# A change to a kernel

A Trainium2 kernel in raw Bass. Each change is traced through the code before it is run; then its result is given, and at the end why.

## The inputs

From the reference program:

~~~python
D_MODEL = 1024
BATCH = 1
SEQ = 512
DEPTH = 1
CTX_LEN = 256
GRID_W = 64
RET_W = D_MODEL // 2
RET_HEADS = 4
RET_HEAD_DIM = RET_W // RET_HEADS
FOURIER_W = D_MODEL - RET_W
FOURIER_GROUPS = 4
FOURIER_GROUP_DIM = FOURIER_W // FOURIER_GROUPS
MIX_W = RET_W + FOURIER_W
IN_W = 4 * RET_W + FOURIER_W
D_FF = ((8 * D_MODEL // 3 + 127) // 128) * 128
CONV_WIDTH = 3
CHUNK = 128
ROPE_BASE = 10000.0
NORM_EPS = 1e-6
N_MOD = 6
CONV_WIDTH_2 = D_MODEL // 2
CONV_KERNEL = 31
N_HEADS = 8
HEAD_DIM = 64
ATT_WIDTH = N_HEADS * HEAD_DIM
N_BRANCH = 2
D_FF_2 = -(-8 * D_MODEL // (3 * 256)) * 256
IN_COLS = 2 * CONV_WIDTH_2 + 3 * ATT_WIDTH + N_BRANCH * D_MODEL
Q_BLOCK = 128
EPS = 1e-6
_drawn_inputs = setup_inputs
def setup_inputs(seed=0):
    out = dict(first_inputs(seed))
    for name, value in second_inputs(seed + 1).items():
        if name != "x":
            out[name + "_2"] = value
    return out
def setup_inputs(seed=0):
    import zlib
    import numpy as np
    out = dict(_drawn_inputs(seed))
    spreads = {}
    factors = {'conv_b': 5.012,
     'pre_mix_g_2': 5.974,
     'post_mix_g_2': 6.766,
     'pre_ffn_g_2': 16.84,
     'post_ffn_g_2': 29.122,
     'conv_b_2': 8.0,
     'conv_ln_g_2': 29.369,
     'conv_ln_b_2': 28.141}
    for name, (base, spread) in spreads.items():
        noise = np.random.default_rng([zlib.crc32(name.encode()), seed]).standard_normal(out[name].shape)
        drawn = base * np.exp(spread * noise) if base else spread * noise
        out[name] = __import__('jax').numpy.asarray(drawn.astype(out[name].dtype))
    for name, factor in factors.items():
        out[name] = (out[name] * factor).astype(out[name].dtype)
    return out
~~~

## The kernel

This version passes the check below. Parts that the changes do not touch are left out, as marked.

~~~python
from contextlib import ExitStack
import numpy as np
import concourse.bass as bass
from concourse import mybir
P = 128
D, L, LC = 1024, 512, 256
KT = D // P
TT, TC = L // P, LC // P
HEADS, HD = 4, 128
RET = HEADS * HD
GROUPS = 4
FF = ((8 * D // 3 + 127) // 128) * 128
FT = FF // P
ROW = 64
NH2, HD2 = 8, 64
CW = 512
CT = CW // P
TAPS = 31
EPS = 1e-6
CH = 2048
NEG = -1e30
C_Q, C_KV, C_F, C_DFT, C_G = 0, 2, 6, 9, (8, 10)
C_OUT = 11
C_UP = 15
C_DOWN = C_UP + FT
C_U = C_DOWN + 12
C_K2, C_V2, C_Q2, C_GATES = C_U + 4, C_U + 6, C_U + 8, C_U + 10
C_MERGE = C_GATES + 8
# ... lines 29 to 35 stand in the diff
STEPS_UP = 24
STEPS_DOWN = STEPS_UP + FT
STEPS_U = STEPS_DOWN + 22
STEPS = KT * ADA_GROUPS
# ... lines 40 to 52 left out
B_O = B_MERGE + 16
B_UP2 = B_O + KT
B_DOWN2 = B_UP2 + 2 * FT
SHIFT_AT, SCALE_AT, GATE_AT = {1: 8, 2: 32, 3: 56}, {1: 16, 2: 40, 3: 64}, {0: 0, 1: 24, 2: 48, 3: 72}
PAIRS = 2 * NH2
SP_W = 11 * P
GATE_ORDER = (*range(12), "mean", 12, 13, "var", 14, 15)
# ... lines 60 to 62 left out
SLOTS = 3
Y_BANKS = {0: (0, 1, 2, 3), 1: (2, 3, 0, 1), 2: (0, 1, 2, 3), 3: (2, 3, 0, 1)}
U_BANKS = (0, 2, 4, 2)
BAND = L + (TT - 1) * P
# ... lines 67 to 73 stand in the diff
    stack = ExitStack()
    with stack:
        KB = 1024
        base = [(nc.sbuf_base + 31) // 32 * 32]
        def fix(name, shape, dt=F):
            size = int(np.prod(shape[1:])) * 4
            t = nc.alloc_sbuf_tensor_at(name, shape, dt, offset=base[0])
            base[0] += (size + 31) // 32 * 32
            return t
        def over(name, shape, at, dt=F):
            return nc.alloc_sbuf_tensor_at(name, shape, dt, offset=int(at))
        vec = fix("vec", [P, NV])
        ones = fix("ones", [P, P])
# ... lines 87 to 89 left out
        scratch = fix("scratch", [P, 2, L])
        ACC_AT = base[0]
        ada_acc = fix("ada_acc", [P, ADA_W])
        sxx, lift = fix("sxx", [P, P]), fix("lift", [P, 4])
        yroot, xroot, xsum = rstd[:, 0:P], rstd[:, P:2 * P], rstd[:, 2 * P:3 * P]
        quarter = fix("quarter", [P, ADA_GROUPS * 32])
        selT = fix("selT", [P, 32])
# ... lines 97 to 103 stand in the diff
        zeta = fix("zeta", [P, 2, HEADS, TC])
        base[0] = (base[0] + 1023) // 1024 * 1024
        xT = fix("xT", [P, KT, L])
        H0 = base[0]
        hH, hL = fix("hH", [P, KT, L], R), fix("hL", [P, KT, L], R)
        W_AT = base[0]
        raw, WH = fix("raw", [P, SLOTS, CH]), fix("WH", [P, SLOTS, CH], R)
        WL = over("WL", [P, SLOTS, CH], W_AT, R)
        HALF_AT = base[0]
        ada_half = fix("ada_half", [P, 2, ADA_W])
        U = base[0]
# ... lines 115 to 122 left out
        csq = over("csq", [P, 2, LC], U + 74 * KB)
# ... lines 124 to 127 left out
        csd_in = over("csd_in", [P, 256], U + 98.5 * KB)
        ctxT = over("ctxT", [P, KT, LC], U + 76 * KB)
        vcH, vcL = over("vcH", [P, TC, 256], U + 80 * KB, R), over("vcL", [P, TC, 256], U + 82 * KB, R)
        csil_pair = over("csil_pair", [P, KT, 32], U + 95.5 * KB)
        csqacc = over("csqacc", [P, LC], U + 96.5 * KB)
        crstd = over("crstd", [P, LC], U + 97.5 * KB)
        ropeT = over("ropeT", [P, 2, L], U + 84 * KB)
        bandT = over("bandT", [P, BAND], U + 88 * KB)
        posT = over("posT", [P, L], U + 91.5 * KB)
        csdH, csdL = over("csdH", [P, 256], U + 93.5 * KB, R), over("csdL", [P, 256], U + 94.5 * KB, R)
        decay = (over("decay0", [P, BAND], U + 96 * KB), over("decay1", [P, BAND], U + 56 * KB))
        sqacc = over("sqacc", [P, L], U + 99.5 * KB)
# ... lines 140 to 150 left out
        GH, GL = over("GH", [P, FT, L], U, R), over("GL", [P, FT, L], U + 44 * KB, R)
# ... lines 152 to 160 left out
        spH = over("spH", [P, 2, SP_W], U + 78 * KB, R)
        spL = over("spL", [P, 2, SP_W], U + 89 * KB, R)
# ... lines 163 to 168 stand in the diff
        odd_sq, last_xy, sums = [], [], []
        for m, at in enumerate((U + 88 * KB, U + 88 * KB, U + 16 * KB, U + 88 * KB)):
            odd_sq.append(over(f"odd_sq{m}", [P, 2, L], at))
            last_xy.append(over(f"last_xy{m}", [P, L], at + 4 * KB))
            sums.append(over(f"sums{m}", [P, 3, L], at + 6 * KB))
        assert U + 101.5 * KB <= nc.sbuf_usable_end, (U, nc.sbuf_usable_end)
        bank = [stack.enter_context(nc.psum_tensor(f"bank{i}", [P, 512], F)) for i in range(8)]
# ... lines 176 to 186 left out
        def v(name, i, n=1):
            return vec[:, VAT[name] + i:VAT[name] + i + n]
# ... lines 189 to 207 left out
        class Chain:
# ... lines 209 to 216 left out
            def link(self, ins):
                self.need(self.mark(ins))
        @block.sync
        def _(sp):
            sp.dma_start(vec[:, :], vecs).then_inc(s.vec_in, 16)
            for half in range(2):
                ks = slice(half * KT // 2, (half + 1) * KT // 2)
                sp.dma_start(xT[:, ks, :], x_t[:, ks, :]).then_inc(x_in[half], 16)
            sp.dma_start(raw[:, 0, :], weights[0]).then_inc(raw_in[0], 16)
            sp.dma_start(selT[:, :], sel).then_inc(s.sel_in, 16)
            for i in range(ADA_FIRST):
# ... lines 228 to 258 stand in the diff
            for a in range(STEPS):
# ... lines 260 to 265 stand in the diff
            own = Chain(act, s.act_own)
            def split_hi(c, width=CH):
                slot = c % SLOTS
                act.wait_ge(raw_in[slot], 16 * (c // SLOTS) + 16)
                A(WH[:, slot, 0:width], raw[:, slot, 0:width], ACT.Copy).then_inc(s.hi_done, 1)
            def norm_hi(m, tmp, hi, width, mul_s, done_s, shift):
                for k in range(KT):
                    act.wait_ge(mul_s, m * KT + k + 1)
                    A(hi[:, k, :], tmp[:, k % 4, 0:width], ACT.Identity, bias=shift(k)).then_inc(done_s, 1)
# ... lines 275 to 277 left out
            def pin_ln_exp():
                act.preload_act_table_set("natural_log_exp_and_others")
            act.wait_ge(s.vec_in, 16)
            act.wait_ge(s.const_set, 1)
# ... lines 282 to 285 left out
            pin_ln_exp()
            for k in range(KT):
# ... lines 288 to 297 stand in the diff
                if c < KT:
                    act.wait_ge(s.mod0_sum, c + 1)
# ... lines 300 to 307 left out
            A(WH[:, 1, 0:CH // 2], raw[:, 1, 0:CH // 2], ACT.Copy).then_inc(s.hi_half, 1)
            A(WH[:, 1, CH // 2:CH], raw[:, 1, CH // 2:CH], ACT.Copy).then_inc(s.hi_done, 1)
# ... lines 310 to 318 stand in the diff
                for n in range(2):
                    act.wait_ge(s.mm_done, done(c, n, of))
                    if first + p:
                        act.wait_ge(s.rope_sum, first + 2 * p + n - 1)
                    A(swapped[0:64, n, :], bank[bank0 + n][64:128, :], ACT.Copy)
                    A(swapped[64:128, n, :], bank[bank0 + n][0:64, :], ACT.Copy).then_inc(s.rope_swap, 1)
                for n in range(2):
                    act.wait_ge(s.rope_sum, first + 2 * p + n + 1)
# ... lines 327 to 331 left out
            def decays(h):
                act.wait_ge(s.decay_arg, h + 1)
# ... lines 334 to 350 stand in the diff
                    split_hi(C_KV + 2 * p + 1)
                rope_pair(p, 6, kH, C_KV + 2 * p, 4, HEADS)
                split_hi(C_KV + 2 * p + 2)
# ... lines 354 to 362 left out
                act.wait_ge(s.mm_done, done(C_KV + 2 * p + 1, 2, 3))
                A(vcH[:, :, :], bank[2][:, :].rearrange("p (t e) -> p t e", t=2), ACT.Copy).then_inc(s.vc_hi, 1)
            def token_decays(h):
# ... lines 366 to 372 stand in the diff
            def o_square(h):
                act.wait_ge(s.o_sum, h + 1)
                A(scratch[:, 1, :], oT[:, h, :], ACT.Square).then_inc(s.osq_ready, 1)
# ... lines 376 to 466 left out
            def out_phase(m, c0):
                pin_ln_exp()
                split_hi(c0 + 1)
                for p in range(4):
# ... lines 471 to 473 left out
                    if p == 3:
                        split_hi(c0 + 5)
                    out_squares(m, 2 * p + 1, done(c0 + p, 1, 2))
            def down_phase(m, c0):
                pin_ln_exp()
# ... lines 479 to 488 stand in the diff
                act.wait_ge(s.ystat_done, m + 1)
                inverse_root(yroot, bank[4][:, 0:P], 1.0 / D, s.root_ready)
            def next_norm(m, c0):
                y_root(m - 1)
# ... lines 493 to 530 left out
            for c0, ready in ((C_K2, s.k2_hi), (C_V2, None), (C_Q2, s.q2_hi)):
                for i in range(4):
# ... lines 533 to 540 left out
                    else:
                        A(q2H[:, i, :], bank[i][:, :], ACT.Copy, scale=HD2 ** -0.5).then_inc(ready, 1)
            pin_ln_exp()
            def gate_copy(i):
                act.wait_ge(s.mm_done, gate_done(i))
                A(gate_buf(i), bank[6 + GATE_ORDER.index(i) % 2][:, :], ACT.Copy).then_inc(s.gate_out, 1)
            def softplus(p):
                w = P * (p % 4 + 1)
                for e in range(2):
# ... lines 550 to 561 stand in the diff
                for e in range(2):
                    act.wait_ge(s.sp_sum, 2 * p + e + 1)
                    if p % 4 and p > 4:
                        act.wait_ge(s.arg_done, 8 * (p // 4))
                    A(spH[:, e, at:at + w], spF[:, e, 0:w], ACT.Copy).then_inc(s.sp_hi, 1)
# ... lines 567 to 573 left out
            for j in range(-1, PAIRS):
# ... lines 575 to 578 left out
                if j == 13:
                    for k in range(CT):
                        act.wait_ge(s.ln_center, k + 1)
                        A(lnsq[:, k, :], cacc[:, k, :], ACT.Square).then_inc(s.lnsq_ready, 1)
# ... lines 583 to 588 left out
                if j >= 11:
                    gate_copy(j - 1)
# ... lines 591 to 597 stand in the diff
            act.preload_act_table(ACT.Silu)
            act.wait_ge(s.ln_mul, CT)
            for k in range(CT):
                A(cacc[:, k, :], cacc[:, k, :], ACT.Silu, scale=v("lng", k), bias=v("lnb", k)).then_inc(s.c_silu, 1)
# ... lines 602 to 622 left out
            for t in range(FT):
                j = t % 2
                if t:
                    split_hi(C_UP2 + t + 2)
                act.wait_ge(s.mm_done, done(C_UP2 + t, 0, 2))
                if t >= 2:
                    act.wait_ge(s.bank_free, B_UP2 + 2 * t - 2)
# ... lines 630 to 637 stand in the diff
            TT_, TS, STT = V.tensor_tensor, V.tensor_scalar, V.scalar_tensor_tensor
            own = Chain(dve, s.dve_own)
            def split_lo(c, width=CH):
                slot = c % SLOTS
                dve.wait_ge(s.hi_done, c + 1)
                TT_(WL[:, slot, 0:width], raw[:, slot, 0:width], WH[:, slot, 0:width], sub).then_inc(s.lo_done, 1)
            def split_lo_parts(c, lead):
                slot = c % SLOTS
                dve.wait_ge(s.hi_done, c + 1)
                for q in range(4):
                    at = slice(CH // 4 * q, CH // 4 * (q + 1))
# ... lines 649 to 679 left out
            def modulation(summed, a, b):
                mod_n[0] += 1
                dve.wait_ge(s.mod_summed, summed)
                bias = v("b_ada", 16 + a, b - a) if b <= 32 else v("b_ada2", a - 32, b - a)
                TT_(mod[:, a:b], bank[7][:, a:b], bias, add).then_inc(s.mod_read, 1)
                dve.wait_ge(s.mod_read, mod_n[0])
            def norm_lo(m, tmp, src, width, hi, lo, shift, gain, mul_s, hi_s, lo_s, root=rstd):
                for k in range(KT + 2):
# ... lines 688 to 692 left out
                    if k >= 2:
                        q = k - 2
                        dve.wait_ge(hi_s, m * KT + q + 1)
# ... lines 696 to 709 stand in the diff
                STT(hL[:, k, :], tmp0[:, k % 4, :], mod0[:, k, 0:1], hH[:, k, :], add, sub).then_inc(s.h_lo, 1)
            dve.wait_ge(s.xroot_ready, 1)
            for c in range(KT):
                dve.wait_ge(s.mod0_done, c + 1)
                turned = bank[2 + c % 2]
                TS(mod0[:, c, :], turned[:, 0:2], v("b_ada", c), None, add)
                TS(gm[:, :, c], turned[:, 2:4], bscale[:, c:c + 1], v("g0", c), add, mult).then_inc(s.gm0_ready, 1)
# ... lines 717 to 719 left out
                STT(tmp0[:, c % 4, :], xT[:, c, :], gm[:, 0, c:c + 1], rstd[:, :], mult, mult).then_inc(s.norm_mul, 1)
# ... lines 721 to 724 left out
            V.tensor_copy(sxx[:, :], bank[4][:, 0:P]).then_inc(s.sxx_ready, 1)
            dve.wait_ge(s.hi_half, 1)
            TT_(WL[:, 1, 0:CH // 2], raw[:, 1, 0:CH // 2], WH[:, 1, 0:CH // 2], sub).then_inc(s.lo_half, 1)
# ... lines 728 to 740 stand in the diff
                    TT_(summed[:, n, :], bank[bank0 + n][:, :], ropeT[:, 0, :], mult)
                    own.link(TT_(swapped[:, n, :], swapped[:, n, :], ropeT[:, 1, :], mult))
                    TT_(summed[:, n, :], summed[:, n, :], swapped[:, n, :], add).then_inc(s.rope_sum, 1)
                    if n == 0:
                        ada_steps(steps)
                for n in range(2):
                    dve.wait_ge(s.rope_hi, first + 2 * p + n + 1)
# ... lines 748 to 758 left out
            split_lo(2)
            rope_pair(0, 0, qH, qL, C_Q, 2, 0)
# ... lines 761 to 767 stand in the diff
            split_lo(3)
            rope_pair(1, 2, qH, qL, C_Q + 1, 2, 0)
# ... lines 770 to 773 left out
            TT_(csdL[:, :], csd_in[:, :], csdH[:, :], sub).then_inc(s.csd_lo, 1)
            for p in range(2):
# ... lines 776 to 783 left out
                for tt in range(TC):
# ... lines 785 to 787 left out
                    for d in range(2):
                        for h in range(2):
                            ins = TS(kctmp[:, d, P * h:P * h + P], bank[4 + tt][:, P * h:P * h + P],
                                     zeta[:, d, 2 * p + h, tt:tt + 1], None, mult)
                    ins.then_inc(s.kc_scaled, 1)
                    dve.wait_ge(s.kc_hi, 2 * p + tt + 1)
# ... lines 794 to 800 stand in the diff
                    V.tensor_copy(vF[:, 2 * n:2 * n + 2, 256 * p:256 * p + 256],
# ... lines 802 to 992 left out
            def down_phase(m, c0, free0, after):
                post_gain(m)
# ... lines 995 to 1008 stand in the diff
            out_phase(0, C_OUT, B_OUT, C_UP, (2, 1, 1, 0))
            assert ada_next[0] == STEPS_UP, ada_next
            for t in range(FT):
# ... lines 1012 to 1100 left out
            for j in range(-1, PAIRS):
# ... lines 1102 to 1121 left out
                if j == 11:
                    assert conv_n[0] == TAPS * CT
# ... lines 1124 to 1130 stand in the diff
            head_pair(3)
            for k in range(CT):
                dve.wait_ge(s.c_hi, k + 1)
                TT_(cL[:, k, :], cacc[:, k, :], cH[:, k, :], sub).then_inc(s.c_lo, 1)
            for p in range(4):
                if p < 3:
                    split_lo(C_MERGE + p + 2)
                for x in range(2):
                    n = 2 * p + x
                    dve.wait_ge(s.mm_done, done(C_MERGE + p, x, 2))
# ... lines 1141 to 1143 left out
                    TT_(scratch[:, 0, :], gate_buf(n), bank[2 * x][:, :], mult)
                    TT_(scratch[:, 1, :], gate_buf(8 + n), bank[2 * x + 1][:, :], mult).then_inc(s.bank_free, 2)
                    dve.wait_ge(s.bank_free, B_MERGE + 2 * (n + 1))
                    TT_(scratch[:, 0, :], scratch[:, 0, :], scratch[:, 1, :], add).then_inc(s.mix_sum, 1)
# ... lines 1148 to 1163 stand in the diff
            def mm3(o, lh, ll, rh, rl, start, stop, skip=False):
                mm(o, lh, rh, start=start, stop=False, skip_group_check=skip)
                mm(o, lh, rl, start=False, stop=False, skip_group_check=skip)
                return mm(o, ll, rh, start=False, stop=stop, skip_group_check=skip)
            def have(c):
                pe.wait_ge(s.lo_done, c + 1)
            def wblock(c, k, a, b):
                slot = c % SLOTS
                return WH[:, slot, 256 * k + a:256 * k + b], WL[:, slot, 256 * k + a:256 * k + b]
            def project(o, c, n, src_h, src_l, ks, start=True, stop=True, ready=None):
                for x, (kb, k) in enumerate(ks):
                    if ready is not None:
                        pe.wait_ge(ready[0], ready[1] + x + 1)
                    wh, wl = wblock(c, kb, P * n, P * n + P)
# ... lines 1178 to 1213 left out
            for c in range(ADA_FIRST + 2):
                if c < ADA_FIRST:
                    pe.wait_ge(adaf_in[c], 16)
                    for k in range(KT):
                        q = 32 * (k % 4)
                        ins = mm(bank[6 + c % 2][q:q + 32, 0:256], csil_pair[:, k, :], adaf[:, c, 256 * k:256 * k + 256],
# ... lines 1220 to 1227 stand in the diff
                    have(0)
                for n in range(2):
                    if c >= 2:
                        k = c - 2
                        pe.wait_ge(s.h_lo, k + 1)
                        wh, wl = wblock(0, k, P * n, P * n + P)
# ... lines 1234 to 1239 left out
            for k in range(KT):
                if k == 4:
                    have(1)
                for n in range(2):
                    wh, wl = wblock(1, k, P * n, P * n + P)
                    ins = mm3(bank[2 + n][:, :], wh, wl, hH[:, k, :], hL[:, k, :], k == 0, k == KT - 1)
# ... lines 1246 to 1254 stand in the diff
                for n in range(2):
                    if p:
                        pe.wait_ge(s.rope_sum, HEADS + n + 1)
                    project(bank[6 + n][:, :], c, n, hH, hL, ALL).then_inc(s.mm_done, step(n, 4))
                def states(q):
                    pe.wait_ge(s.kc_lo, 2 * q + 2)
                    pe.wait_ge(s.vc_lo, q + 1)
                    for d in range(2):
                        for h in range(2):
                            at = slice(P * (2 * d + h), P * (2 * d + h) + P)
# ... lines 1265 to 1412 left out
            def late_stats(m):
                pe.wait_ge(s.yy_ready, (m + 1) * KT)
                token_sums(4, odd_sq[m][:, 0, :], False, True).then_inc(s.ystat_done, 1)
                if m < 3:
                    pe.wait_ge(s.zz_ready, (m + 1) * KT)
# ... lines 1418 to 1424 stand in the diff
                    pe.wait_ge(s.xroot_ready, m + 2)
                    spread(5, xroot).then_inc(s.x_spread, 1)
            def lead(c, banks, at):
                have(c + 1)
                for k in range(KT):
                    pe.wait_ge(s.h_hi, at + k + 1)
                    for j in range(2):
                        for x in range(2):
                            wh, wl = wblock(c + j, k, P * x, P * x + P)
# ... lines 1434 to 1437 left out
                    for j in range(2):
                        for x in range(2):
                            wh, wl = wblock(c + j, k, P * x, P * x + P)
# ... lines 1441 to 1477 left out
            def down_phase(m, c0, free0, tiles_before):
                for p in range(4):
                    for j in range(3):
                        c = c0 + 3 * p + j
                        have(c)
                        ks = [(k, 8 * j + k) for k in range(min(8, FT - 8 * j))]
                        for n in range(2):
                            t = 2 * p + n
                            o = bank[Y_BANKS[m][t % 4]][:, :]
                            if j == 0:
                                free(free0 + t)
                            last = j == 2 and t == KT - 1
                            if last:
                                project(o, c, n, GH, GL, ks[:-1], False, False)
                                early_stats(m)
                            ins = project(o, c, n, GH, GL, ks[-1:] if last else ks, j == 0, j == 2,
                                          ready=(s.ffn_lo, tiles_before + 8 * j) if p == 0 and n == 0 else None)
                            if j == 2:
                                ins.then_inc(s.mm_done, step(n, 2))
                            elif n == 1:
                                ins.then_inc(s.mm_done, 16)
                        if m == 1 and 3 * p + j == 3:
                            mod_sum(5, 1)
                late_stats(m)
# ... lines 1502 to 1549 left out
            def gate_half():
# ... lines 1551 to 1559 left out
                if part:
                    ins.then_inc(s.mm_done, step(i % 2, 2))
                    if i in (11, 13):
# ... lines 1563 to 1569 stand in the diff
                if p == 0:
                    pe.wait_ge(s.bank_free, B_Q2 + 2)
                elif p == 1:
                    pe.wait_ge(s.bank_free, B_MERGE)
# ... lines 1574 to 1620 left out
            for p in range(4):
                have(C_MERGE + p)
                for x, y in ((0, 1), (1, 1), (0, 0), (1, 0)) if p == 0 else ((0, 1), (0, 0), (1, 1), (1, 0)):
# ... lines 1624 to 1629 left out
                    if y == 0:
                        ins.then_inc(s.mm_done, step(x, 2))
            out_phase(2, C_O, B_O, mgH, mgL, (s.mix_lo, KT))
            pe.wait_ge(s.bank_free, B_UP2)
            lead(C_UP2, (0, 2), 3 * KT)
            third(C_UP2 + 2, 4, 2)
            for t in range(3, FT):
                have(C_UP2 + t)
# ... lines 1638 to 1644 stand in the diff
def col(i, width=P):
    return slice(i * width, (i + 1) * width)
def weight_stream(w_in, w_out, w_up, w_down, w_in2, w_conv, w_att, w_o, w_ffn_in, w_ffn_out, dft):
    out = np.zeros((N_CHUNKS, P, CH), np.float32)
    def put(c, w, cols, at=0):
        t = tiles(w, cols)
        out[c, :, at:at + t.shape[1] * 256] = t.reshape(P, -1)
# ... lines 1652 to 1658 left out
    for p in range(4):
        put(C_OUT + p, w_out, [col(p, 256)])
        put(C_MERGE + p, w_conv, [col(p, 256)])
        put(C_MERGE + p, w_att, [col(p, 256)], CH // 2)
        put(C_O + p, w_o, [col(p, 256)])
        put(C_U + p, w_in2, [col(p), col(4 + p)])
# ... lines 1665 to 1671 stand in the diff
    for p in range(2):
        put(C_Q2 + p, w_in2, [col(4 + p, 256)])
        put(C_K2 + p, w_in2, [col(6 + p, 256)])
# ... lines 1675 to 1678 left out
def tables():
# ... lines 1680 to 1685 left out
    rope = np.stack([np.concatenate([cos, cos]), np.concatenate([-sin, sin])], 1).astype(f32)
    band = (np.arange(BAND)[None, :] - np.arange(P)[:, None] - (TT - 1) * P).astype(f32)
    pos = np.broadcast_to(np.arange(1, L + 1, dtype=f32), (P, L)).copy()
    e = np.outer(np.arange(P), np.arange(P)) % P * (2 * np.pi / P)
    csd = (np.concatenate([np.cos(e), np.sin(e)], 1) / 256.0).astype(f32)
# ... lines 1691 to 1695 left out
    masks = np.stack([np.eye(P), np.where(key >= query, NEG, 0.0), np.where(key >= query, -1.0, 0.0),
                      -np.ones((P, P))], 1).astype(f32)
    return rope, band, pos, csd, dft, masks
def kernel(x, c, ctx, c_ctx, w_ada, b_ada, g_mix_pre, g_mix_post, g_ffn_pre, g_ffn_post, w_in,
# ... lines 1700 to 1708 left out
    rope, band, pos, csd, dft, masks = tables()
    decays = np.concatenate([np.asarray(ret_decay_fwd)[0], np.asarray(ret_decay_bwd)[0]])
    m = np.arange(LC, dtype=np.float32).reshape(TC, P).T
    vecs = np.concatenate(
# ... lines 1713 to 1718 left out
    ada = np.stack([tiles(np.asarray(w_ada)[0], [col(i), col(KT + i)]).reshape(P, CH) for i in range(ADA_FIRST)])
    later = np.concatenate([np.asarray(w_ada)[0][:, 2 * D:], np.asarray(ada_w_2)[0]], axis=1)
    ada_later = later.reshape(KT, P, ADA_GROUPS, ADA_W).transpose(2, 0, 1, 3).reshape(STEPS, P, ADA_W)
    arrays = {"weights": stream, "ada": ada, "ada_later": ada_later, "x_t": feature_major(x, L), "ctx_t": feature_major(ctx, LC),
              "vecs": vecs, "rope": rope, "band": band, "pos": pos, "csd": csd, "masks": masks,
              "sel": np.tile(np.eye(32, dtype=np.float32), (4, 1))}
# ... lines 1725 to 1731 stand in the diff
~~~

## The check

Each version is built for the chip and then run in the instruction-level simulator with its race detector on. The run must end, and the outputs must be finite and agree with the reference within bounds. A version can fail by a data race, a semaphore race, a deadlock, NaN or inf, wrong values, a read of memory that it has not written, or a refusal by the build. The simulator fills memory that was never written with NaN and refuses most reads of bytes that still belong to an earlier tile. The race detector takes semaphore waits and drains, with what follows from them, as order. Queue order serves between TensorE's matmuls and transposes, except in the row-tile case below; on another engine it does not order a compute instruction's write after an earlier compute instruction's read, whatever the distance. It also counts as data races, when nothing orders them, two engines on one PSUM bank and 32-partition quadrant, reads included; two matmuls from different row tiles of one tiling mode into one bank and quadrant; and two Pool instructions in which different Q7 cores both read or both write the same 16 partitions, the cores being counted from each operand's start partition. A wait on an engine's compute instruction covers its earlier compute instructions. Most reads of SBUF or PSUM bytes last written under another tensor's name are refused, padding included.

## Change 1, to the kernel above

~~~diff
--- before.py
+++ after.py
@@ -29,7 +29,7 @@
 C_O = C_MERGE + 4
 C_UP2 = C_O + 4
 C_DOWN2 = C_UP2 + FT
-N_CHUNKS = C_DOWN2 + 12
+N_CHUNKS = C_DOWN2 + FT // 2
 ADA_FIRST = 8
 ADA_W = 1024
 ADA_GROUPS = 10
@@ -67,7 +67,7 @@
 HALF, FOLD = L // 2, L // 2 + 2
 DFT_W = 4 * FOLD
 MIX_ORDER = (4, 0, 5, 1, 6, 7, 2, 3)
-def build(nc, weights, ada, ada_later, x_t, ctx_t, vecs, rope, band, pos, csd, masks, sel, out):
+def build(nc, weights, ada, ada_later, x_t, ctx_t, vecs, rope, band, pos, csd, masks, sel, x_rows, gain_row, out):
     F, R = mybir.dt.float32, mybir.dt.float32r
     ALU, ACT = mybir.AluOpType, mybir.ActivationFunctionType
     mult, add, sub = ALU.mult, ALU.add, ALU.subtract
@@ -97,7 +97,8 @@
         mod0 = fix("mod0", [P, 16, 2])
         mod = fix("mod", [P, KT * ADA_GROUPS])
         gm = fix("gm", [P, 2, KT])
-        gp = fix("gp", [P, KT])
+        gp, gp3, gpT = fix("gp", [P, KT]), fix("gp3", [P, 32]), fix("gpT", [P, 32])
+        ysum, ybias, yscale = fix("ysum", [P, 2 * TT]), fix("ybias", [P, TT]), fix("yscale", [P, TT])
         bscale = fix("bscale", [P, KT])
         lg = fix("lg", [P, 3, 2 * HEADS])
         eps = fix("eps", [P, 1])
@@ -163,6 +164,8 @@
         mgH, mgL = over("mgH", [P, KT, L], H0 + 16 * KB, R), over("mgL", [P, KT, L], U + 78 * KB, R)
         atF = over("atF", [P, 2, L], HALF_AT)
         sptmp, spF = scratch, over("spF", [P, 2, L], ACC_AT)
+        xB, gpB = over("xB", [P, 4, L], HALF_AT), over("gpB", [P, D], ACC_AT)
+        x_tok, y_tok = over("x_tok", [P, TT, D], H0), over("y_tok", [P, TT, D], H0 + 16 * KB)
         mask_in = over("mask_in", [P, 4, P], U + 16 * KB)
         lnsq = over("lnsq", [P, CT, L], U)
         cH, cL = over("cH", [P, CT, L], U, R), over("cL", [P, CT, L], U + 8 * KB, R)
@@ -228,31 +231,33 @@
                 sp.dma_start(adaf[:, i, :], ada[i]).then_inc(adaf_in[i], 16)
             sp.dma_start(raw[:, 1, :], weights[1]).then_inc(raw_in[1], 16)
             sp.dma_start(ctxT[:, :, :], ctx_t).then_inc(s.ctx_in, 16)
-            sp.dma_start(ropeT[:, :, :], rope).then_inc(s.rope_in, 16)
-            sp.dma_start(csd_in[:, :], csd).then_inc(s.csd_in, 16)
+            sp.dma_start(ropeT[:, :, :], rope).then_inc(s.tables_in, 16)
+            sp.dma_start(csd_in[:, :], csd).then_inc(s.tables_in, 16)
             def load_chunk(c):
                 if c >= SLOTS:
                     sp.wait_ge(s.mm_done, 16 * (c - SLOTS + 1))
                 sp.dma_start(raw[:, c % SLOTS, :], weights[c]).then_inc(raw_in[c % SLOTS], 16)
             load_chunk(2)
-            sp.dma_start(bandT[:, :], band).then_inc(s.band_in, 16)
-            sp.dma_start(posT[:, :], pos).then_inc(s.pos_in, 16)
+            sp.dma_start(bandT[:, :], band).then_inc(s.places_in, 16)
+            sp.dma_start(posT[:, :], pos).then_inc(s.places_in, 16)
             for c in range(3, C_U + 5):
                 load_chunk(c)
             sp.dma_start(mask_in[:, :, :], masks).then_inc(s.mask_in, 16)
             for c in range(C_U + 5, N_CHUNKS):
                 load_chunk(c)
-            for k in range(KT):
-                sp.wait_ge(s.x_new, 3 * KT + k + 1)
-                sp.dma_start(out[:, k, :], xT[:, k, :]).then_inc(s.out_done, 16)
-            sp.wait_ge(s.out_done, 16 * KT)
+            for i in range(2 * TT):
+                sp.wait_ge(s.x_new, 3 * KT + i + 1)
+                at = slice(CW * (i % 2), CW * (i % 2) + CW)
+                sp.dma_start(out[P * (i // 2):P * (i // 2) + P, at], x_tok[:, i // 2, at]).then_inc(s.out_done, 16)
+            sp.wait_ge(s.out_done, 16 * 2 * TT)
         @block.gpsimd
         def _(pool):
             nc.gpsimd.memset(csil_pair[:, :, :], 0.0).then_inc(s.const_set, 1)
             nc.gpsimd.memset(eps[:, :], EPS).then_inc(s.const_set, 1)
             nc.gpsimd.memset(ones[:, :], 1.0).then_inc(s.const_set, 1)
             nc.gpsimd.memset(lift[:, :], 0.0).then_inc(s.const_set, 1)
-            pool.wait_ge(s.const_set, 4)
+            nc.gpsimd.memset(gp3[:, :], 0.0).then_inc(s.const_set, 1)
+            pool.wait_ge(s.const_set, 5)
             for q in range(4):
                 nc.gpsimd.memset(lift[32 * q:32 * q + 1, q:q + 1], 1.0).then_inc(s.const_set, 1)
             pool.wait_ge(s.mod0_sum, ADA_FIRST)
@@ -260,6 +265,22 @@
                 if a >= 2:
                     pool.wait_ge(s.ada_read, a - 1)
                 pool.dma_start(ada_half[:, a % 2, :], ada_later[a]).then_inc(ada_in[a % 2], 16)
+            pool.wait_ge(s.turned, 1)
+            for q in range(4):
+                pool.dma_start(gain_row.rearrange("(k q j) -> q k j", q=4, j=32)[q], gpT[32 * q:32 * q + KT, :])\
+                    .then_inc(s.rows_out, 16)
+            pool.wait_ge(s.rows_out, 64)
+            pool.dma_start(gpB[:, :], gain_row.partition_broadcast(P)).then_inc(s.rows_in, 16)
+            for k in range(KT):
+                pool.wait_ge(s.turned, k + 2)
+                blocks = xB[:, k % 4, :].rearrange("p (b j) -> p b j", j=32)
+                for q in range(4):
+                    at = slice(P * k + 32 * q, P * k + 32 * q + 32)
+                    pool.dma_start(x_rows[:, at].rearrange("(b i) j -> i b j", i=32), blocks[32 * q:32 * q + 32, :, :])\
+                        .then_inc(s.rows_out, 16)
+                pool.wait_ge(s.rows_out, 64 * (k + 2))
+            pool.wait_ge(s.mm_done, 16 * C_DOWN2)
+            pool.dma_start(x_tok[:, :, :], x_rows.rearrange("(t p) c -> p t c", p=P)).then_inc(s.rows_in, 16)
         @block.scalar
         def _(act):
             A = nc.scalar.activation
@@ -288,10 +309,10 @@
                 if k % 4 == 0:
                     act.wait_ge(x_in[k // 4], 16)
                 if k >= 3:
-                    act.wait_ge(s.xsq0_used, k - 2)
-                A(scratch[:, k % 2, :] if k else sqacc[:, :], xT[:, k, :], ACT.Square).then_inc(s.xsq0_ready, 1)
+                    act.wait_ge(s.sq_used, k - 2)
+                A(scratch[:, k % 2, :] if k else sqacc[:, :], xT[:, k, :], ACT.Square).then_inc(s.sq_ready, 1)
             split_hi(0)
-            act.wait_ge(s.xstat_done, 1)
+            act.wait_ge(s.stat_done, 1)
             act.wait_ge(s.const_set, 2)
             inverse_root(rstd[:, :], bank[5][:, :], 1.0 / D, s.xroot_ready)
             for c in range(KT + 1):
@@ -310,9 +331,9 @@
             act.wait_ge(s.ctx_in, 16)
             for k in range(KT):
                 if k >= 3:
-                    act.wait_ge(s.csq_used, k - 2)
-                A(csq[:, k % 2, :] if k else csqacc[:, :], ctxT[:, k, :], ACT.Square).then_inc(s.csq_ready, 1)
-            act.wait_ge(s.lg_abs, 1)
+                    act.wait_ge(s.sq_used, KT - 1 + k - 2)
+                A(csq[:, k % 2, :] if k else csqacc[:, :], ctxT[:, k, :], ACT.Square).then_inc(s.sq_ready, 1)
+            act.wait_ge(s.lg_step, 1)
             own.link(A(lg[:, 1, :], lg[:, 1, :], ACT.Exp))
             A(lg[:, 1, :], lg[:, 1, :], ACT.Ln, bias=1.0).then_inc(s.lg_ln, 1)
             def rope_pair(p, bank0, dst, c, of, first):
@@ -334,17 +355,17 @@
                 A(decay[h % 2][:, :], decay[h % 2][:, :], ACT.Exp).then_inc(s.decay_ready, 1)
             split_hi(2)
             rope_pair(0, 0, qH, C_Q, 2, 0)
-            act.wait_ge(s.cstat_done, 1)
+            act.wait_ge(s.stat_done, 2)
             inverse_root(crstd[:, :], bank[4][:, 0:LC], 1.0 / D, s.croot_ready)
             norm_hi(0, tmpc, hcH, LC, s.cnorm_mul, s.hc_hi, lambda k: mod0[:, k, 1:2])
             split_hi(3)
             rope_pair(1, 2, qH, C_Q + 1, 2, 0)
-            act.wait_ge(s.lg_ready, 1)
+            act.wait_ge(s.lg_step, 2)
             for d in range(2):
                 for h in range(HEADS):
                     A(zeta[:, d, h, :], v("mpos", d * TC, TC), ACT.Exp,
                       scale=lg[:, 0, d * HEADS + h:d * HEADS + h + 1]).then_inc(s.zeta_exp, 1)
-            act.wait_ge(s.csd_in, 16)
+            act.wait_ge(s.tables_in, 32)
             A(csdH[:, :], csd_in[:, :], ACT.Copy).then_inc(s.csd_hi, 1)
             for p in range(2):
                 if p:
@@ -366,7 +387,7 @@
                 if h:
                     act.wait_ge(s.cross_read, h)
                 else:
-                    act.wait_ge(s.pos_in, 16)
+                    act.wait_ge(s.places_in, 32)
                 A(xi[:, 0, :], posT[:, :], ACT.Exp, scale=lg[:, 0, h:h + 1]).then_inc(s.xi_ready, 1)
                 A(xi[:, 1, :], posT[:, :], ACT.Exp, scale=lg[:, 1, HEADS + h:HEADS + h + 1],
                   bias=lg[:, 2, HEADS + h:HEADS + h + 1]).then_inc(s.xi_ready, 1)
@@ -479,10 +500,10 @@
                 for p in range(4):
                     for j in range(3):
                         q = 3 * p + j
-                        if q < (11 if m == 1 else 10):
+                        if q < 11:
                             split_hi(c0 + q + 2)
                     out_squares(m, 2 * p, done(c0 + 3 * p + 2, 0, 2))
-                    if m == 1 and p == 3:
+                    if p == 3:
                         split_hi(c0 + 13)
                     out_squares(m, 2 * p + 1, done(c0 + 3 * p + 2, 1, 2))
             def y_root(m):
@@ -550,12 +571,12 @@
                     act.wait_ge(s.z_done, 2 * p + e + 1)
                     if p:
                         act.wait_ge(s.sp_sum, 2 * p + e - 1)
-                    A(sptmp[:, e, 0:w], bank[2 * (p % 2) + e][:, 0:w], ACT.Abs).then_inc(s.sp_abs, 1)
+                    A(sptmp[:, e, 0:w], bank[2 * (p % 2) + e][:, 0:w], ACT.Abs).then_inc(s.sp_step, 1)
                 for e in range(2):
-                    act.wait_ge(s.sp_abs, 2 * p + e + 1)
-                    A(sptmp[:, e, 0:w], sptmp[:, e, 0:w], ACT.Exp, scale=-1.0).then_inc(s.sp_exp, 1)
+                    act.wait_ge(s.sp_step, 4 * p + e + 1)
+                    A(sptmp[:, e, 0:w], sptmp[:, e, 0:w], ACT.Exp, scale=-1.0).then_inc(s.sp_step, 1)
                 for e in range(2):
-                    act.wait_ge(s.sp_exp, 2 * p + e + 1)
+                    act.wait_ge(s.sp_step, 4 * p + e + 3)
                     A(sptmp[:, e, 0:w], sptmp[:, e, 0:w], ACT.Ln, bias=1.0).then_inc(s.sp_ln, 1)
             def softplus_hi(p):
                 w, at = P * (p % 4 + 1), sp_at(p)
@@ -591,7 +612,7 @@
                 if j >= 0:
                     weigh(j)
                 if j == 14:
-                    act.wait_ge(s.lnvar_done, 1)
+                    act.wait_ge(s.lnstat_done, 2)
                     inverse_root(rstd[:, :], bank[7][:, :], 1.0 / CW, s.lnroot_ready)
                 if j in GATE_HI_AT:
                     split_hi(C_GATES + GATE_HI_AT.index(j) + 1)
@@ -630,8 +651,18 @@
                 A(tA[:, j, :], bank[2 * (t % 3)][:, :], ACT.Silu).then_inc(s.ffn_silu, 1)
                 act.wait_ge(s.bank_free, B_UP2 + 2 * t + 2)
                 A(GH[:, t, :], tB[:, j, :], ACT.Copy).then_inc(s.ffn_hi, 1)
-            down_phase(3, C_DOWN2)
-            y_root(3)
+            pin_ln_exp()
+            for q in range(FT // 2 - 2):
+                split_hi(C_DOWN2 + q + 2)
+            for i in range(2 * TT):
+                t, half = divmod(i, 2)
+                act.wait_ge(s.y_done, i + 1)
+                A(scratch[:, half, :], bank[i][:, :], ACT.Square, accum_out=ysum[:, i:i + 1]).then_inc(s.yy_ready, 1)
+                if half:
+                    act.wait_ge(s.yy_ready, 3 * KT + i + 1)
+                    act.wait_ge(s.y_scaled, 3 * KT + 3 * t + 1)
+                    own.link(A(yscale[:, t:t + 1], ysum[:, i:i + 1], ACT.Ln, bias=ybias[:, t:t + 1], scale=1.0 / D))
+                    A(yscale[:, t:t + 1], yscale[:, t:t + 1], ACT.Exp, scale=-0.5).then_inc(s.root_ready, 1)
         @block.vector
         def _(dve):
             V = nc.vector
@@ -696,14 +727,14 @@
                         STT(lo[:, q, :], tmp[:, q % 4, 0:width], shift(q), hi[:, q, :], add, sub).then_inc(lo_s, 1)
             dve.wait_ge(s.vec_in, 16)
             dec = v("dec", 0, 2 * HEADS)
-            STT(lg[:, 1, :], dec, -1.0, dec, mult, ALU.min).then_inc(s.lg_abs, 1)
+            STT(lg[:, 1, :], dec, -1.0, dec, mult, ALU.min).then_inc(s.lg_step, 1)
             own.link(TS(lg[:, 0, :], dec, 0.0, None, ALU.min))
             own.link(TS(bscale[:, :], v("b_ada", KT, KT), 1.0, None, add))
             for k in range(1, KT):
-                dve.wait_ge(s.xsq0_ready, k + 1)
+                dve.wait_ge(s.sq_ready, k + 1)
                 if k > 1:
-                    dve.wait_ge(s.xsq0_used, k - 1)
-                TT_(sqacc[:, :], sqacc[:, :], scratch[:, k % 2, :], add).then_inc(s.xsq0_used, 1)
+                    dve.wait_ge(s.sq_used, k - 1)
+                TT_(sqacc[:, :], sqacc[:, :], scratch[:, k % 2, :], add).then_inc(s.sq_used, 1)
             split_lo(0)
             def h_lo(k):
                 dve.wait_ge(s.h_hi, k + 1)
@@ -728,13 +759,13 @@
             dve.wait_ge(s.hi_done, 2)
             TT_(WL[:, 1, CH // 2:CH], raw[:, 1, CH // 2:CH], WH[:, 1, CH // 2:CH], sub).then_inc(s.lo_done, 1)
             for k in range(1, KT):
-                dve.wait_ge(s.csq_ready, k + 1)
+                dve.wait_ge(s.sq_ready, KT + k + 1)
                 if k > 1:
-                    dve.wait_ge(s.csq_used, k - 1)
-                TT_(csqacc[:, :], csqacc[:, :], csq[:, k % 2, :], add).then_inc(s.csq_used, 1)
+                    dve.wait_ge(s.sq_used, KT - 1 + k - 1)
+                TT_(csqacc[:, :], csqacc[:, :], csq[:, k % 2, :], add).then_inc(s.sq_used, 1)
             def rope_pair(p, bank0, hi, lo, c, of, first, steps=0):
                 if first + p == 0:
-                    dve.wait_ge(s.rope_in, 16)
+                    dve.wait_ge(s.tables_in, 32)
                 for n in range(2):
                     dve.wait_ge(s.mm_done, done(c, n, of))
                     dve.wait_ge(s.rope_swap, first + 2 * p + n + 1)
@@ -761,7 +792,7 @@
             dve.wait_ge(s.lg_ln, 1)
             own.link(TT_(lg[:, 0, :], lg[:, 0, :], lg[:, 1, :], sub))
             TS(lg[:, 1, :], lg[:, 0, :], -1.0, None, mult)
-            TS(lg[:, 2, :], lg[:, 0, :], float(L + 1), None, mult).then_inc(s.lg_ready, 1)
+            TS(lg[:, 2, :], lg[:, 0, :], float(L + 1), None, mult).then_inc(s.lg_step, 1)
             dve.wait_ge(s.croot_ready, 1)
             norm_lo(0, tmpc, ctxT, LC, hcH, hcL, lambda k: mod0[:, k, 1:2], lambda k: gm[:, 1, k:k + 1],
                     s.cnorm_mul, s.hc_hi, s.hc_lo, crstd)
@@ -794,7 +825,7 @@
                     TT_(kcL[:, tt, :, :], kctmp[:, :, :], kcH[:, tt, :, :], sub).then_inc(s.kc_lo, 1)
                 if p:
                     dve.wait_ge(s.kc_lo, 4)
-                    dve.wait_ge(s.band_in, 16)
+                    dve.wait_ge(s.places_in, 32)
                     decay_args(0)
                 for n in range(2):
                     dve.wait_ge(s.mm_done, done(C_KV + 2 * p + 1, n, 3))
@@ -995,14 +1026,13 @@
                 for p in range(4):
                     for j in range(3):
                         q = 3 * p + j
-                        if q < (11 if m == 1 else 10):
+                        if q < 11:
                             split_lo(c0 + q + 2)
-                        if m == 1 and q < 11:
                             ada_steps(2)
                             if q == 4:
                                 modulation(4, 40, 48)
                     out_tile(m, 2 * p, free0)
-                    if m == 1 and p == 3:
+                    if p == 3:
                         split_lo(c0 + 13)
                     out_tile(m, 2 * p + 1, free0)
                 boundary(m, after)
@@ -1124,7 +1154,7 @@
                     dve.wait_ge(s.conv_tap, TAPS * CT)
                     channel_sum(cacc)
                 if j == 12:
-                    dve.wait_ge(s.lnsum_done, 1)
+                    dve.wait_ge(s.lnstat_done, 1)
                     own.link(TS(rstd[:, :], bank[6][:, :], 1.0 / CW, None, mult))
                     for k in range(CT):
                         TT_(cacc[:, k, :], cacc[:, k, :], rstd[:, :], sub).then_inc(s.ln_center, 1)
@@ -1148,16 +1178,40 @@
                     dve.wait_ge(s.mix_hi, KT + n + 1)
                     TT_(mgL[:, n, :], scratch[:, 0, :], mgH[:, n, :], sub).then_inc(s.mix_lo, 1)
             out_phase(2, C_O, B_O, C_UP2)
+            dve.wait_ge(s.const_set, 9)
+            own.link(TT_(gp3[:, 0:KT], mod[:, GATE_AT[3]:GATE_AT[3] + KT], v("p3", 0, KT), mult))
+            V.transpose(gpT[:, :], gp3[:, :]).then_inc(s.turned, 1)
+            dve.wait_ge(s.x_new, 3 * KT)
             for t in range(FT):
                 j = t % 2
                 if t:
                     split_lo(C_UP2 + t + 2)
+                if 1 <= t <= KT:
+                    if t > 4:
+                        dve.wait_ge(s.rows_out, 64 * (t - 3))
+                    V.transpose(xB[:, (t - 1) % 4, :], xT[:, t - 1, :]).then_inc(s.turned, 1)
                 dve.wait_ge(s.ffn_silu, FT + t + 1)
                 dve.wait_ge(s.mm_done, done(C_UP2 + t, 1, 2))
                 TT_(tB[:, j, :], tA[:, j, :], bank[2 * (t % 3) + 1][:, :], mult).then_inc(s.bank_free, 2)
                 dve.wait_ge(s.ffn_hi, FT + t + 1)
                 TT_(GL[:, t, :], tB[:, j, :], GH[:, t, :], sub).then_inc(s.ffn_lo, 1)
-            down_phase(3, C_DOWN2, B_DOWN2, None)
+            for q in range(FT // 2 - 2):
+                split_lo(C_DOWN2 + q + 2)
+            dve.wait_ge(s.rows_in, 32)
+            for i in range(2 * TT):
+                t, half = divmod(i, 2)
+                at = slice(CW * half, CW * half + CW)
+                dve.wait_ge(s.yy_ready, 3 * KT + i + 1)
+                if half == 0:
+                    TS(ybias[:, t:t + 1], ysum[:, i:i + 1], 1.0 / D, EPS, mult, add).then_inc(s.y_scaled, 1)
+                TT_(y_tok[:, t, at], bank[i][:, :], gpB[:, at], mult).then_inc(s.y_scaled, 1)
+                if half:
+                    dve.wait_ge(s.y_scaled, 3 * KT + 3 * t + 3)
+                    dve.wait_ge(s.root_ready, 3 + t + 1)
+                    for x in range(2):
+                        at = slice(CW * x, CW * x + CW)
+                        STT(x_tok[:, t, at], y_tok[:, t, at], yscale[:, t:t + 1], x_tok[:, t, at], mult, add)\
+                            .then_inc(s.x_new, 1)
         @block.tensor
         def _(pe):
             mm = nc.tensor.matmul
@@ -1220,8 +1274,8 @@
                                  start=(k < 4), stop=(k >= 4), skip_group_check=True)
                     ins.then_inc(s.mod0_sum, 1)
                 if c == 0:
-                    pe.wait_ge(s.xsq0_used, KT - 1)
-                    mm(bank[5][:, :], ones[:, :], sqacc[:, :], start=True, stop=True).then_inc(s.xstat_done, 1)
+                    pe.wait_ge(s.sq_used, KT - 1)
+                    mm(bank[5][:, :], ones[:, :], sqacc[:, :], start=True, stop=True).then_inc(s.stat_done, 1)
                     token_sums(4, sqacc[:, :], True, True).then_inc(s.xsum_done, 1)
                     pe.wait_ge(s.sel_in, 16)
                 if c == 2:
@@ -1246,9 +1300,9 @@
                     if k == KT - 1:
                         ins.then_inc(s.mm_done, step(n, 2))
                 if k == 5:
-                    pe.wait_ge(s.csq_used, KT - 1)
+                    pe.wait_ge(s.sq_used, 2 * (KT - 1))
                     pe.wait_ge(s.sxx_ready, 1)
-                    mm(bank[4][:, 0:LC], ones[:, :], csqacc[:, :], start=True, stop=True).then_inc(s.cstat_done, 1)
+                    mm(bank[4][:, 0:LC], ones[:, :], csqacc[:, :], start=True, stop=True).then_inc(s.stat_done, 1)
             for p in range(2):
                 slot, c = 0, C_KV + 2 * p
                 have(c)
@@ -1418,7 +1472,7 @@
                     token_sums(5, odd_sq[m][:, 1, :], False, True).then_inc(s.zstat_done, 1)
                     pe.wait_ge(s.xy_ready, (m + 1) * KT)
                     token_sums(6, last_xy[m][:, :], False, True).then_inc(s.xystat_done, 1)
-                pe.wait_ge(s.const_set, 8)
+                pe.wait_ge(s.const_set, 9)
                 pe.wait_ge(s.root_ready, m + 1)
                 spread(4, yroot).then_inc(s.y_spread, 1)
                 if m < 3:
@@ -1563,7 +1617,7 @@
                         gate_free(q + 1)
                         pe.wait_ge(s.ln_part, 3 if i == 11 else 6)
                         mm(bank[6 + (q + 1) % 2][:, :], ones[:, :], lnsq[:, 0, :], start=True, stop=True)\
-                            .then_inc(s.lnsum_done if i == 11 else s.lnvar_done, 1)
+                            .then_inc(s.lnstat_done, 1)
             def scores(p):
                 a, x = divmod(p, 4)
                 j, w = 3 - x, P * (x + 1)
@@ -1638,7 +1692,31 @@
                 for x in range(2):
                     pe.wait_ge(s.bank_free, B_UP2 + 2 * (t - 3) + x + 1)
                     project(bank[2 * (t % 3) + x][:, :], C_UP2 + t, x, hH, hL, ALL).then_inc(s.mm_done, step(x, 2))
-            down_phase(3, C_DOWN2, B_DOWN2, FT)
+            def rows(q, t, half, first, last):
+                at = slice(P * t, P * t + P)
+                o = bank[2 * t + half][:, :]
+                for kk in range(2):
+                    k, ws = 2 * q + kk, slice(D * kk + CW * half, D * kk + CW * half + CW)
+                    slot = (C_DOWN2 + q) % SLOTS
+                    wh, wl = WH[:, slot, ws], WL[:, slot, ws]
+                    ins = mm3(o, GH[:, k, at], GL[:, k, at], wh, wl, first and kk == 0, last and kk == 1)
+                return ins
+            Q = FT // 2
+            for q in range(Q - 2):
+                have(C_DOWN2 + q)
+                pe.wait_ge(s.ffn_lo, FT + 2 * q + 2)
+                for t in (3, 1, 2, 0):
+                    if q == 0 and t < 3:
+                        pe.wait_ge(s.bank_free, B_UP2 + 2 * (FT, FT - 2, FT - 1)[t])
+                    for half in range(2):
+                        ins = rows(q, t, half, q == 0, False)
+                ins.then_inc(s.mm_done, 16)
+            have(C_DOWN2 + Q - 1)
+            pe.wait_ge(s.ffn_lo, 2 * FT)
+            for t in range(TT):
+                for half in range(2):
+                    rows(Q - 2, t, half, False, False)
+                    rows(Q - 1, t, half, False, True).then_inc(s.y_done, 1)
 def tiles(w, cols):
     k = w.shape[0] // P
     return np.concatenate([w[:, c].reshape(k, P, -1) for c in cols], axis=2).transpose(1, 0, 2)
@@ -1665,7 +1743,8 @@
         for j in range(3):
             rows = slice(8 * j * P, min(8 * j + 8, FT) * P)
             put(C_DOWN + 3 * p + j, w_down[rows], [col(p, 256)])
-            put(C_DOWN2 + 3 * p + j, w_ffn_out[rows], [col(p, 256)])
+    for q in range(FT // 2):
+        out[C_DOWN2 + q] = w_ffn_out[2 * q * P:2 * (q + 1) * P].reshape(2, P, D).transpose(1, 0, 2).reshape(P, CH)
     for t in range(FT):
         put(C_UP + t, w_up, [col(t), col(FT + t)])
         put(C_UP2 + t, w_ffn_in, [col(t), col(FT + t)])
@@ -1725,7 +1804,9 @@
     arrays = {k: np.ascontiguousarray(a) for k, a in arrays.items()}
     nc = bacc.Bacc("TRN2", target_bir_lowering=False, num_devices=1, dynamic_dma_scratch_size=1024)
     args = {k: nc.dram_tensor(k, a.shape, mybir.dt.float32, kind="ExternalInput").ap() for k, a in arrays.items()}
-    out = nc.dram_tensor("out_t", (P, KT, L), mybir.dt.float32, kind="ExternalOutput").ap()
-    build(nc, out=out, **args)
+    out = nc.dram_tensor("out_t", (L, D), mybir.dt.float32, kind="ExternalOutput").ap()
+    x_rows = nc.dram_tensor("x_rows", (L, D), mybir.dt.float32, kind="Internal").ap()
+    gain_row = nc.dram_tensor("gain_row", (D,), mybir.dt.float32, kind="Internal").ap()
+    build(nc, x_rows=x_rows, gain_row=gain_row, out=out, **args)
     r = run_bass_kernel_spmd(nc, [arrays], core_ids=[0])
-    return r.results[0]["out_t"].transpose(2, 1, 0).reshape(1, L, D)
+    return r.results[0]["out_t"].reshape(1, L, D)
~~~

### Trace

1. Hunks in order.
- N_CHUNKS becomes C_DOWN2+11.
- `build` gains DRAM tensors `x_rows` and `gain_row`.
- Small tiles gp3, gpT, ysum, ybias and yscale are added.
- Overlays are added: xB on HALF_AT, gpB on ACC_AT, x_tok at H0, y_tok at H0+16 KB.
- Semaphores merge into tables_in, places_in, sq_ready, sq_used, stat_done, lg_step, sp_step and lnstat_done.
- const_set grows to 9.
- Pool gains row DMAs on turned, rows_out and rows_in.
- ACT, DVE and PE replace `down_phase(3)` with a token-major product in banks 0 to 7.
- The stream packs `w_ffn_out` in 11 chunks, and the output is stored by rows.

2. Merged DMA semaphores: could 16 of the 32 come from the wrong transfer? Rope and csd each add 16 to tables_in, and both readers wait for 32. Band and pos do likewise on places_in. The Trainium skill's DMA page warns that two transfers sharing a semaphore can meet an intermediate wait early; here only the full total is awaited, so the hazard does not arise.

3. Merged compute counters.
- sq_ready: eight ACT x squares, then eight context squares. The DVE context loop waits KT+k+1 (k=1: 10; k=7: 16).
- sq_used: seven then seven. ACT's context k=3 waits 7+1=8, the addition that consumed k=1, whose buffer `csq[:, 1]` is reused. PE waits 7, then 14.
- stat_done goes 1 then 2 from PE; lg_step 1 then 2 from DVE; lnstat_done 1 then 2 from PE.
- sp_step: four per p. Abs ends at 4p+2; Exp waits 4p+e+1; Ln waits 4p+e+3. For p=1 these are 5, 6, 7, 8.
Each counter has one producing engine in program order, so no foreign increment meets a wait.

4. const_set: five memsets, `pool.wait_ge(s.const_set, 5)`, four lift writes, total 9. DVE and late_stats wait 9. The waits for 1 and 2 still name csil_pair and eps. All 32 columns of gp3 are zeroed before DVE writes columns 0 to 7 and transposes; `own.link` orders that write before the transpose.

5. Gain row: is the layout right? Blockwise, gpT[32q+k, j] = gp3[32q+j, k], the gain of feature 128k+32q+j. The DMA view "(k q j) -> q k j" puts it there. Four DMAs give rows_out 64, awaited before the broadcast into gpB. The readiness of mod[72:80] depends on omitted lines, but spF already reuses ada_acc's bytes before this point, which is consistent with the ada steps having ended.

6. Residual rows: xB[32q+i, 32b+j] = xT feature 128k+32q+j, token 32b+i. The destination "(b i) j -> i b j" takes exactly that (32 x 16 x 32). Slot reuse: t=5 overwrites slot 0 and waits 64*2=128, the gain's 64 plus k=0's 64. Pool does not issue k=1 until 128 is reached, so k=1 cannot fill in for k=0. At t=8 the wait is 320, which is k=3 finished. Last total: 64+512=576, awaited before x_rows is read back.

7. Does xB collide with atF or ada_half? DVE waits `x_new, 3*KT`; if those increments are DVE's own, as the omitted boundary implies, the wait also covers earlier DVE reads, and ACT's hi copies precede the dependent lo work. gpB over spF: the DMA follows `turned` 1, which comes after the attention work. No reader remains in the printed lines.

8. x_tok and y_tok overlay hH and hL (16 KB each, exactly [P,4,1024] fp32). Could the up projection still be reading? Pool waits `mm_done, 16 * C_DOWN2`, so all up chunks are complete. DVE writes y_tok only after rows_in 32, which includes the x_tok load issued behind that wait. Both tiles are written under their own names before being read.

9. PE banks at q=0, with FT=22. Tile 19 used banks 2,3, tile 20 banks 4,5 and tile 21 banks 0,1. Waits: t=1 needs 2*20 (tile 19), t=2 needs 2*21 (tile 20), t=0 needs 2*22 (tile 21). Each matches. Banks 6 and 7 have no new wait, but `ffn_lo FT+2` lies behind ACT and DVE work that follows the last statistics reads.

10. Chunk stream: could it stall? ACT and DVE split C_DOWN2+1 at t=21, then q=0..8 gives C_DOWN2+2 to +10. Loading +10 waits mm_done 16*(C_DOWN2+8), posted after q=7. PE posts q=0..8, then uses chunks 9 and 10 after `have(C_DOWN2 + 10)`. No stall. All of them load before the output DMAs on the sync queue.

11. Values: the stationary operand GH[:, 2q+kk, tokens] is [128,128]; the moving slice is D*kk+512*half, 512 columns, one 2 KiB bank. Packing `reshape(2,P,D).transpose(1,0,2)` puts row 128(2q+kk)+p at column D*kk+d. start comes only at q=0, kk=0, stop at q=10, kk=1. The first_mm rule on the Trainium skill's PSUM page is kept, since each bank holds one group.

12. Tail, i=0: ACT squares bank 0 after y_done 1 and posts yy_ready 25; only then does DVE read bank 0, so the two engines never share it. DVE posts y_scaled +1 (ybias) and +2. At i=1 ACT waits its own yy_ready 26 and y_scaled 25, runs Ln then Exp, and posts root_ready 4. DVE waits y_scaled 27 and root_ready 4. For t=3: y_scaled 34 then 36, root_ready 7. No cycle. ACT's scratch reuse at i=2 follows its own wait at i=1. The bases 24 and 3 rest on omitted increments that match late_stats' `(m + 1) * KT` and `m + 1`; y_scaled's own base is not printed.

13. Tail formula: Ln(ysum_odd/D + ysum_even/D + EPS), then exp(-0.5·), gives the inverse root. x_tok gains y·gain·scale. x_new rises two per t, in the order sync awaits: i=0 at 25, i=7 at 32.

14. Operands: no Pool instruction or DMA touches PSUM, fp32 matches on every DMA, and VectorE has one PSUM input per instruction. `fix` grows by 352 bytes, with 1 KiB rounding behind it; the total cannot be formed without NV.

15. Forecast: a pass. The riskiest access is the x_tok load over hH, closed by `pool.wait_ge(s.mm_done, 16 * C_DOWN2)`. What remains is the space margin and the omitted y_scaled base.

Verdict before the run: it passes the check (chance of passing: 77 in 100).

### Result

The version passed the check. It also gave the right result on a Trainium2 chip.

## Why change 1 passed

A near version failed with a data race:

~~~text
RaceCondition: Serialization hazard (Pool instruction with Q7 core 0 writing SBUF partitions 32-47 then Pool instruction with Q7 core 2 writing SBUF partitions 32-47): the earlier instruction is Pool instruction #10 and engine Pool is only synchronized with Pool instructions through #8 when the current instruction issues; two Q7 cores both reading, or both writing, the same 16 SBUF partitions at the same time can corrupt data and hang the Pool engine (seen on trn2 hardware). Make the Pool engine wait for the earlier instruction's completion before it issues the current one.
Earlier instruction:
[cut]
~~~

From that version to this one:

~~~diff
--- before.py
+++ after.py
@@ -257,8 +257,8 @@
             nc.gpsimd.memset(ones[:, :], 1.0).then_inc(s.const_set, 1)
             nc.gpsimd.memset(lift[:, :], 0.0).then_inc(s.const_set, 1)
-            pool.wait_ge(s.const_set, 4)
+            nc.gpsimd.memset(gp3[:, :], 0.0).then_inc(s.const_set, 1)
+            pool.wait_ge(s.const_set, 5)
             for q in range(4):
                 nc.gpsimd.memset(lift[32 * q:32 * q + 1, q:q + 1], 1.0).then_inc(s.const_set, 1)
-            nc.gpsimd.memset(gp3[:, :], 0.0).then_inc(s.const_set, 1)
             pool.wait_ge(s.mod0_sum, ADA_FIRST)
             for a in range(STEPS):
@@ -1473,5 +1473,5 @@
                     pe.wait_ge(s.xy_ready, (m + 1) * KT)
                     token_sums(6, last_xy[m][:, :], False, True).then_inc(s.xystat_done, 1)
-                pe.wait_ge(s.const_set, 8)
+                pe.wait_ge(s.const_set, 9)
                 pe.wait_ge(s.root_ready, m + 1)
                 spread(4, yroot).then_inc(s.y_spread, 1)
~~~

The place that could most easily have broken is the zeroing of `gp3` on Pool. The rule comes from the message: two Pool instructions in which different Q7 cores both write the same 16 partitions need the Pool engine to wait for the earlier one's completion. Cores are counted from the operand's start partition.

In the near version the `gp3` memset stood after the four one-partition `lift` writes, with no wait between. The `lift` write at q=1 starts at partition 32, so core 0 writes in partitions 32-47. The memset starts at partition 0, so core 2 writes 32-47. The message names exactly that pair of cores and partitions, core 0 first. Its instructions are likely that `lift` write and the `gp3` memset.

In this version the memset joins the other whole-height memsets, which start at partition 0 and so put each core on the same partitions. `pool.wait_ge(s.const_set, 5)` then stands between all five and the `lift` writes. Those four start at 0, 32, 64 and 96 and touch disjoint partitions. The total is 5 + 4 = 9, the count `late_stats` and DVE await. The version passed the check and was right on the chip.

The trace in hindsight. Step 4 counted `const_set` to 9 and named the zeroing, but it did not test the Q7 cores, which is where the near version broke; the trace closed the semaphore side only. Step 15 called the `x_tok` load riskiest; its wait `16 * C_DOWN2` holds. The pass settles the doubts on the `y_scaled` base and the space total (steps 12, 14). Steps 5, 7 and 12 rested on left-out lines: `mod` readiness, the `x_new` producer, and the bases of `yy_ready`, `root_ready` and `y_scaled`.

To carry over. When a memset is added on Pool beside writes that start at other partitions, count the Q7 cores from each operand's start partition and look for a completion wait between any two in which different cores write the same 16 partitions.
